# Two-layer modulated step with convolution, gated state heads and projections

A Trainium2 kernel in Tile, and a series of changes to it. Each change is traced through the code, then its result is given.

The kernel runs two layers over 384 tokens held as 16 chunks of 128 features. TensorE does the projections as three float32r products per chunk, from weight halves that ScalarE rounds to `hi` and VectorE or GpSimd reduces to `lo`, while DMA queues stream `w32` tiles. `mod_job` computes the modulation of a chunk, and its generator `finish`, which `phase("v")` and `phase("p")` advance between matmul slots, calls `make_hn` to build the normalised input. Accumulators sit in PSUM pools, with four banks under tag `pg`; their evictions wait in `pending` and `slot` pops them. The code writes every engine's queue itself, guided by modelled clocks, and Tile supplies the semaphores and gives each tile its slot at its first write.

## The inputs

The reference program's inputs, by name, type and shape:

~~~text
x_prompt: float32 [1, 128, 2048]
x_sample: float32 [1, 256, 2048]
state_delta: float32 [1, 2, 2, 8, 128, 128]
c: float32 [1, 2048]
c_ctx: float32 [2048]
w_mod: float32 [2, 2048, 6144]
b_mod: float32 [2, 6144]
norm_g: float32 [2, 2048]
w_in: float32 [2, 2048, 11296]
conv_a_w: float32 [2, 31, 1024]
conv_a_b: float32 [2, 1024]
ln_a_g: float32 [2, 1024]
ln_a_b: float32 [2, 1024]
w_pa: float32 [2, 1024, 2048]
conv_qkv_w: float32 [2, 3, 3072]
a_log: float32 [2, 2, 8]
dt_bias: float32 [2, 2, 8]
head_norm_g: float32 [2, 128]
w_pb: float32 [2, 1024, 2048]
w_o: float32 [2, 2048, 2048]
final_norm_g: float32 [2048]
~~~

## The kernel

This version passes the check below. Parts that the changes do not touch are left out, as marked.

~~~python
from contextlib import ExitStack
import concourse.bass as bass
import concourse.tile as tile
from concourse import mybir
from concourse._compat import with_exitstack
F32 = mybir.dt.float32
F32R = mybir.dt.float32r
I32 = mybir.dt.int32
AF = mybir.ActivationFunctionType
ALU = mybir.AluOpType
P = 128
D = 2048
KT = D // P
NTOK = 384
NB = 3
CTX = slice(0, 128)
LAT = slice(128, 384)
DEPTH = 2
H = 8
NI = 6
CW = 31
GW = 64
EPS = 1e-6
NEG = -1.0e30
POOL = 4
OPEN = 18
WT = 5
NA = 3
DX = 7
DY = 5
DZ = 12
TP = 33
PD = 4
CX = 1
HNA = 2
MG = 0.3
WL = 1.5
SAME = 0.125
CROSS = 0.2
SLACK = 0.2
RAW_J = (6, 12)
EARLY_J = (1, 2, 4, 6, 8, 10, 11, 12, 14)
START = ("", "eeFE", "FEEE", "FEEE", "FEEE", "FEE", "FEE", "FEE", "F")
FILL = 0.0
PAR = [("norm_g", 16), ("b_mod", 48), ("conv_w", 8 * CW), ("conv_b", 8), ("ln_g", 8),
       ("ln_b", 8), ("cqkv", 24 * 3), ("hn_g", 1), ("a_log", 16), ("dt_bias", 16)]
PAR_OFF = {}
_o = 0
for _n, _w in PAR:
    PAR_OFF[_n] = (_o, _o + _w)
    _o += _w
NPAR = _o
CST = [("ident", 128), ("mask_f", 128), ("mask_b", 128), ("xmask", 64), ("hmask", 32), ("lowneg", 1), ("hsel", 2),
       ("ones", 128), ("sel32", 32), ("sel2", 2)]
CST_OFF = {}
_o = 0
for _n, _w in CST:
    CST_OFF[_n] = (_o, _o + _w)
    _o += _w
NCST = _o
@with_exitstack
def hybrid_step_kernel(ctx: ExitStack, tc: tile.TileContext, x_in, cvec, w_mod, w_modt, w_first, w_in, w_ba,
                       w_p, w_o, params, fin_g, state, consts, tris, y_out, st_out):
    nc = tc.nc
    ctx.enter_context(tc.manual_schedule())
    clock = {"pe": 0.0, "dve": 0.0, "act": 0.0, "pool": 0.0, "sp": 0.0, "dma": 0.0}
    pull = [lambda t: False]
    port = {"dve": [], "pool": []}
    booked = {}
    last = [0.0]
    def size(ap):
        n = 1
        for v in ap.shape[1:]:
            n *= v
        return n
    def region(ap):
# ... lines 77 to 82 left out
        return off // pst, off // pst + pn, off % pst, off % pst + f
    def ready(e, outs, ins):
        t = 0.0
        for aps, wr in ((ins, False), (outs, True)):
            for ap in aps:
                a, b, c, d = region(ap)
                for r in booked.get(ap.tensor.name, ()):
                    if r[0] < b and a < r[1] and r[2] < d and c < r[3]:
                        for fin, eng in ((r[4], r[5]), (r[6], r[7]))[:2 if wr else 1]:
                            if eng == e:
                                fin += SAME if e in ("dve", "act", "pool") else -1.0
                            else:
                                fin += CROSS
                            t = max(t, fin)
        return t
    def port_free(e, t):
        for a, b in port["pool" if e == "dve" else "dve"]:
            if a <= t < b:
                return b
        return t
    def on_port(e, ins):
        return e == "pool" or not any(x.tensor.name.startswith(("pm", "pg", "px")) for x in ins)
    def book(e, cost, outs, ins, latency=0.0):
# ... lines 106 to 126 left out
        return fin
    def aps(*a):
        return [x for x in a if isinstance(x, bass.AP)]
    def act(out, in_, func, **k):
        rows_ = aps(k.get("scale"), k.get("bias"))
        c = (0.05 if in_.tensor.name.startswith("p") else 0.093) + 0.093 * len(rows_) + size(in_) * 0.834e-3
        book("act", c, [out] + aps(k.get("accum_out")), [in_] + rows_)
        return nc.scalar.activation(out, in_, func, **k)
    array = [(128, True, True)]
    def mm_(out, lhsT, rhs, start, stop):
        n = size(rhs)
        rows_, cols = lhsT.shape[0], size(lhsT)
        if rhs.dtype == F32R:
            c = (n + 32) / 2400.0
        elif rows_ == 128 and cols == 128:
            c = max(n, 120) / 600.0 + 0.01
        elif rows_ == 128:
            c = n / 2400.0 + 0.01
        else:
            c = 0.03 if rows_ == 32 else 0.05
        shape = (rows_, cols > 32, cols > 64)
        if shape != array[0]:
            c += 0.1
            array[0] = shape
        book("pe", c, [out], [lhsT, rhs])
        return nc.tensor.matmul(out, lhsT, rhs, start=start, stop=stop)
    def transpose(out, in_):
        book("pe", 0.11, [out], [in_])
        nc.tensor.transpose(out, in_, ident)
    filler = []
    filling = [False]
    def one_fill():
        while filler:
            filling[0] = True
            try:
                return next(filler[0]) != "wait"
            except StopIteration:
                filler.pop(0)
            finally:
                filling[0] = False
        return False
    def vec(f, rate=1.04e-3, e="dve", base=0.069):
        def g(**k):
            row = aps(k.get("scalar"), k.get("scalar1"))
            ins = aps(k.get("in0"), k.get("in1"), k.get("in_")) + row
            outs = [k["out"]] + aps(k.get("accum_out"))
            def start():
                t = max(ready(e, outs, ins), clock[e])
                return port_free(e, t) if on_port(e, ins) else t
# ... lines 176 to 191 left out
    pset = vec(lambda out, value: nc.gpsimd.memset(out, value), 1e-3, "pool", 0.05)
    def dma(out, in_, q="sp", after=0.0):
        eng = {"sp": nc.sync, "act": nc.scalar, "pool": nc.gpsimd}[q]
        t = clock[q] = max(clock[q], ready(q, [out], [in_]), after)
        n = 1
        for v in out.shape:
            n *= v
        fin = t + n * 4 / 250e3
        if n >= 16384 and in_.tensor.name.startswith("in_"):
            fin = clock["dma"] = max(clock["dma"], t) + n * 4 / 365e3
        book(q, 1.0 if q == "pool" else 0.35, [out], [in_], fin - t + 2.0)
        eng.dma_start(out=out, in_=in_)
    cpool = ctx.enter_context(tc.tile_pool(name="cpool", bufs=1))
    lpool = ctx.enter_context(tc.tile_pool(name="lpool", bufs=1))
    wpool = ctx.enter_context(tc.tile_pool(name="wpool", bufs=3))
    big = ctx.enter_context(tc.tile_pool(name="big", bufs=36))
    tmp = ctx.enter_context(tc.tile_pool(name="tmp", bufs=7))
    hpool = ctx.enter_context(tc.tile_pool(name="hpool", bufs=8))
    sub = ctx.enter_context(tc.tile_pool(name="sub", bufs=1))
    sml = ctx.enter_context(tc.tile_pool(name="sml", bufs=2))
    dram = ctx.enter_context(tc.tile_pool(name="dram", bufs=1, space=bass.MemoryType.DRAM))
    ps_m = ctx.enter_context(tc.tile_pool(name="ps_m", bufs=3, space=bass.MemoryType.PSUM))
    ps_g = ctx.enter_context(tc.tile_pool(name="ps_g", bufs=4, space=bass.MemoryType.PSUM))
    ps_x = ctx.enter_context(tc.tile_pool(name="ps_x", bufs=1, space=bass.MemoryType.PSUM))
    def t2(shape, dt=F32):
        return big.tile(list(shape), dt, tag="t2", name="t2")
    def t1(shape=(P, NTOK), dt=F32):
        return tmp.tile(list(shape), dt, tag="t1", name="t1")
    def h1(shape):
        return hpool.tile(list(shape), F32, tag="h1", name="h1")
    def sm(n, shape, bufs=2):
        return sml.tile(list(shape), F32, tag=n, name=n, bufs=bufs)
    def pm():
        return ps_m.tile([P, NTOK], F32, tag="pm", name="pm")
    banks = []
    def bank_free(n):
        rs = booked.get(n, ())
        return max(max(r[4], r[6]) for r in rs) if any(r[7] for r in rs) else 1e9
    def pg(shape):
        t = ps_g.tile(list(shape), F32, tag="pg", name="pg")
        n = t.tensor.name
        if len(banks) < 4:
            banks.append(n)
        else:
            i = min(range(4), key=lambda j: bank_free(banks[j]))
            f = bank_free(banks[i])
            if f < 1e9:
                booked[n] = [[0, 128, 0, 1 << 30, f, "free", f, ""]]
            banks[i] = n
        return t
    def enough(need):
        return 4 - len(banks) + sum(bank_free(n) + CROSS <= clock["pe"] for n in banks) >= need
    def px(shape):
        return ps_x.tile(list(shape), F32, tag="px", name="px")
    def blk(ap):
        return ap.rearrange("p (b i) -> p b i", b=NB)
    cst = cpool.tile([P, NCST], F32, name="cst")
    par = [cpool.tile([P, NPAR], F32, name=f"par{l}") for l in range(DEPTH)]
    fing = cpool.tile([P, KT], F32, name="fing")
    cv = cpool.tile([P, KT, 2], F32, name="cv")
    def C(n):
        a, b = CST_OFF[n]
        return cst[:, a:b]
    def PR(l, n):
        a, b = PAR_OFF[n]
        return par[l][:, a:b]
    ident, ones = C("ident"), C("ones")
    dma(out=cv, in_=cvec, q="act")
    dma(out=cst, in_=consts, q="act")
    dma(out=par[0], in_=params[0], q="act")
    x_spill = dram.tile([KT, P, NTOK], F32, name="x_spill")
    parts = {}
    gpart = dram.tile([DEPTH * 88, P, NTOK], F32, name="gpart")
    gdram = [dram.tile([48, P], F32, name=f"gdram{l}") for l in range(DEPTH)]
    csil = cpool.tile([P, KT, 32], F32, name="csil")
    cth = cpool.tile([P, KT, 2], F32, name="cth")
    pset(out=csil, value=0.0)
    act(cth, cv, AF.Tanh, scale=0.5)
    ts(out=cv, in0=cv, scalar1=0.5, scalar2=None, op0=ALU.mult)
    stt(out=csil[:, :, 0:2], in0=cth, scalar=1.0, in1=cv, op0=ALU.add, op1=ALU.mult)
    modt = [cpool.tile([P, 48, 2], F32, name=f"modt{l}") for l in range(DEPTH)]
    amul = [cpool.tile([P, KT, 2], F32, name=f"amul{l}") for l in range(DEPTH)]
    ghalf = [cpool.tile([P, KT, 2], F32, name=f"ghalf{l}") for l in range(DEPTH)]
    cqh = [PR(l, "cqkv").rearrange("p (a b) -> p a b", b=3) for l in range(DEPTH)]
    cwh = [PR(l, "conv_w").rearrange("p (a b) -> p a b", b=CW) for l in range(DEPTH)]
    def halve(l):
        for n in ("cqkv", "conv_w", "ln_g", "ln_b"):
            ts(out=PR(l, n), in0=PR(l, n), scalar1=0.5, scalar2=None, op0=ALU.mult)
    halves = []
    dma_at, conv_at, low_at = [0], [0], [0]
    NW32, LA = 3, 2
    def need_dma(n):
        while dma_at[0] < min(n, len(halves)):
            h = halves[dma_at[0]]
            h["w"] = wpool.tile([P, 8, P], F32, tag="w32", name="w32", bufs=NW32)
            i = dma_at[0]
            for a, b, src in h["src"] if isinstance(h["src"], list) else ((0, 8, h["src"]),):
                dma(out=h["w"][:, a:b, :], in_=src, after=halves[i - NW32]["freed"] if i >= NW32 else 0.0)
            dma_at[0] += 1
    def convert(h):
        h["hi"] = wpool.tile([P, 8, P], F32R, tag="whi", name="whi", bufs=LA + 1)
        h["lo"] = wpool.tile([P, 8, P], F32R, tag="wlo", name="wlo", bufs=LA + 1)
        act(h["hi"], h["w"], AF.Copy)
    def low_part(h):
        f = ptt if h["pool"] else tt
        f(out=h["lo"], in0=h["w"], in1=h["hi"].bitcast(F32), op=ALU.subtract)
        h["free"] = True
        h["freed"] = clock["pool" if h["pool"] else "dve"] + CROSS
    lowering = [False]
    def next_low():
        h = halves[low_at[0]]
        low_at[0] += 1
        lowering[0] = True
        low_part(h)
        lowering[0] = False
    def one_low(t):
        if low_at[0] >= conv_at[0] or lowering[0] or halves[low_at[0]]["pool"]:
            return False
        h = halves[low_at[0]]
        if port_free("dve", max(clock["dve"], ready("dve", [h["lo"]], [h["w"], h["hi"]]))) >= t - SLACK:
            return False
        next_low()
        return True
    pull[0] = one_low
    def low_parts():
        while low_at[0] < conv_at[0]:
            next_low()
    hold = [True]
    def weights(cur):
        while not hold[0] and conv_at[0] < min(cur + LA + 1, len(halves)):
            i = conv_at[0]
            if i >= NW32 and not halves[i - NW32].get("free"):
                break
            need_dma(i + 1)
            if i > cur and ready("act", [], [halves[i]["w"]]) > max(clock["act"], clock["pe"]) + CX:
                break
            convert(halves[i])
            conv_at[0] += 1
            if i <= cur:
                next_low()
        n = dma_at[0]
        while n < len(halves) and n < conv_at[0] + NW32 and (n < NW32 or halves[n - NW32].get("free")):
            n += 1
        need_dma(n)
    def mm3(acc, h, i, pair, first, last):
        hi, lo = h["hi"][:, i, :], h["lo"][:, i, :]
        mm_(acc, hi, pair[:, 0, :], start=first, stop=False)
        mm_(acc, hi, pair[:, 1, :], start=False, stop=False)
        mm_(acc, lo, pair[:, 0, :], start=False, stop=last)
    def split(pair, src, hi_act=True, lo_eng=None):
        if hi_act:
            act(pair[:, 0, :], src, AF.Copy)
        else:
            vcopy(out=pair[:, 0, :], in_=src)
        (lo_eng or tt)(out=pair[:, 1, :], in0=src, in1=pair[:, 0, :].bitcast(F32), op=ALU.subtract)
    tasks = []
    def spawn(gen, wait=0):
        t = [gen, wait, "v", 1]
        tasks.append(t)
        return t
    def phase(ph):
        for t in list(tasks):
            if t[2] != ph:
                continue
            if ph == "p" and (clock["pe"] < t[1] or not enough(t[3])):
                continue
            if ph == "v" and t[1] > 0:
                t[1] -= 1
                if t[1] > 0:
                    continue
            last[0] = 0.0
            try:
                r = next(t[0])
            except StopIteration:
                tasks.remove(t)
                continue
            matrix = isinstance(r, str)
            t[2] = "p" if matrix else "v"
            t[1] = max(last[0], clock["dve"], clock["act"]) + MG if matrix else (r or 1)
            t[3] = int(r[1:] or 1) if matrix else 1
    def settle(done):
        while not done():
            while one_fill():
                pass
            phase("v")
            clock["pe"] += 1.0
            for e in ("dve", "act"):
                clock[e] = max(clock[e], clock["pe"])
            if low_at[0] < len(halves):
                weights(at_half[0])
                low_parts()
            phase("p")
    def fill():
        while clock["dve"] < clock["pe"] + FILL and one_fill():
            pass
    pending = []
    at_half = [-1]
    evicting = [iter(())]
    def finish_eviction():
        for _ in evicting[0]:
            pass
        evicting[0] = ()
    def flush():
        finish_eviction()
        while pending:
            for _ in pending.pop(0)() or ():
                pass
    def free_bank():
        while len(banks) == 4 and min(map(bank_free, banks)) >= 1e9 and (pending or evicting[0]):
            finish_eviction()
            evicting[0] = (pending.pop(0)() if pending else None) or ()
    def slot(cur, mms):
        phase("v")
        finish_eviction()
        while len(pending) > PD:
            for _ in pending.pop(0)() or ():
                pass
        g = evicting[0] = iter((pending.pop(0)() if pending else None) or ())
        next(g, None)
        low_parts()
        if cur is not None:
            at_half[0] = cur
            weights(cur)
        load_mods()
        next(g, None)
        mms()
        fill()
        phase("p")
    def mod_job(l, cs):
        w = []
        def load(n):
            for a in ((0, 3, 6), (9, 12, 15))[n]:
                b = min(a + 3, KT)
                t = t2([P, 3, 2, P])
                dma(out=t[:, 0:b - a], in_=w_mod[cs[0]][:, a:b])
                w.append(t)
        def run():
            free_bank()
            v = pg([P, 2, P])
            def mms(a=0, b=KT):
                for k in range(a, b):
                    g = 32 * (k % 4)
                    mm_(v[g:g + 32], csil[:, k, :], w[k // 3][:, k % 3], start=(k < 4), stop=(k >= 12))
            if cs[0]:
                slot(last_half[0], mms)
            else:
                for a in range(0, KT, 3):
                    slot(last_half[0], lambda a=a: mms(a, min(a + 3, KT)))
            live[0] -= 6
            spawn(finish(v))
        def finish(v):
            vs = t1([P, 2, P])
            act(vs, v, AF.Copy)
            yield "p"
            o = pg([P, 2, P])
            for i in range(2):
                transpose(o[:, i, :], vs[:, i, :])
            yield
            k = cs[0]
            m = modt[l][:, k:k + 17:16, :]
            vsum(out=m, in_=o.rearrange("p i (g c) -> p i c g", g=4)[:, :, 0:2, :], axis=mybir.AxisListType.X, op=ALU.add)
            tt(out=m, in0=m, in1=PR(l, "b_mod")[:, k:k + 17:16].unsqueeze(2).to_broadcast([P, 2, 2]), op=ALU.add)
            stt(out=amul[l][:, k, :], in0=modt[l][:, 16 + k, :], scalar=1.0,
                in1=PR(l, "norm_g")[:, k:k + 1].to_broadcast([P, 2]), op0=ALU.add, op1=ALU.mult)
            while "v" not in rs_x:
                yield
            make_hn(l, k)
            live[0] += 1 - (k % 2)
            yield "p"
            ba_mm(k)
            hn_done.add(k)
        return {"w": w, "load": [lambda n=n: load(n) for n in range(2)], "run": run}
    live = [KT // 2 + 1]
    last_half = [-1]
    loads, n_loads = [], [0]
    def load_mods(n=0):
        while n_loads[0] < len(loads) and (
                n_loads[0] < n or live[0] + 3 <= TP and clock["dma"] < clock["pe"] + (DX if n_loads[0] < DZ else DY)):
            loads[n_loads[0]]()
            n_loads[0] += 1
            live[0] += 3
    hn_done = set()
    mod_done = set()
    def mod_rows(groups):
# ... lines 476 to 478 left out
        def load(i):
            if i < len(todo):
                kh, l, c = todo[i]
                tiles[i] = sub.tile([P, 1024], F32, tag="ax", name="wm", bufs=NA)
# ... lines 483 to 498 left out
        part = lpool.tile([P, 48, 2, 4], F32, tag="part", name="part", bufs=1)
        junk = px([P, 512])
        for i, (kh, l, c) in enumerate(todo):
# ... lines 502 to 515 left out
            for gl, c0, n in groups:
                if kh == 1 and (l, c) == (gl, c0 + n - 1):
# ... lines 518 to 526 left out
                    mod_done.add((l, c0))
    def sumsq(dst, src, first, eng):
        if first:
            act(dst, src, AF.Square)
        else:
            s = t1()
            act(s, src, AF.Square)
            eng(out=dst, in0=dst, in1=s, op=ALU.add)
    def rsqrt(x, tag, n=NB):
# ... lines 536 to 545 left out
        return y
    def rows(acc, n, out, more=None):
        s = pg([P, NB])
        for b in range(NB):
            mm_(s[:, b:b + 1], blk(acc)[:, b, :], ones[:, 0:1], start=True, stop=more is None)
            if more is not None:
                mm_(s[:, b:b + 1], blk(more)[:, b, :], ones[:, 0:1], start=False, stop=True)
        yield
        m = sm("rm", [P, NB])
        ts(out=m, in0=s, scalar1=1.0 / n, scalar2=EPS, op0=ALU.mult, op1=ALU.add)
        r = rsqrt(m, "rr")
        yield "p"
        o = pg([P, NB, P])
        for b in range(NB):
            transpose(o[:, b, :], r[:, b:b + 1].to_broadcast([P, P]))
        yield
        out.append(t1())
        rs_x["ps"] = o.rearrange("p b i -> p (b i)")
        act(out[0], rs_x["ps"], AF.Copy)
    def now(gen):
        for _ in gen:
            pass
    hn = [None] * KT
    xt = [None] * KT
    xpair = [None] * (KT // 2)
    acc_x = {}
    rs_x = {}
    def load_x0():
        big_x = []
        for k2 in range(KT // 2):
            x = t2([P, 2, NTOK])
            dma(out=x, in_=x_in[2 * k2:2 * k2 + 2].rearrange("k p n -> p k n"))
            xt[2 * k2], xt[2 * k2 + 1] = x[:, 0, :], x[:, 1, :]
            big_x.append(x)
        acc = t2([P, 2, NTOK])
        for k in range(0, KT, 2):
            x = big_x[k // 2]
            s = t2([P, 2, NTOK]) if k else acc
            act(s, x, AF.Square)
            if k:
                tt(out=acc, in0=acc, in1=s, op=ALU.add)
        acc_x["v"], acc_x["more"] = acc[:, 0, :], acc[:, 1, :]
    ba = {}
    raw, open_next = {}, []
    def make_raws():
        while (1, 0) not in mod_done:
            yield
        for k in range(8):
            while xt[k] is None:
                yield
            h = t1([P, NTOK + 2])
            for s, sl in ((0, CTX), (1, LAT)):
                act(h[:, sl], xt[k][:, sl], AF.Copy, scale=amul[1][:, k, s:s + 1])
            vcopy(out=h[:, NTOK:], in_=modt[1][:, k, :])
            raw[k] = t2([P, 2, NTOK + 2], F32R)
            split(raw[k], h, False, ptt)
            yield
    def load_ba(l):
        ba["w"] = t2([P, KT, 32])
        dma(out=ba["w"], in_=w_ba[l])
    def make_hn(l, k, lo_eng=ptt):
        if k == 0:
            if l:
                load_ba(l)
            ba["ps"] = px([P, NTOK])
        u, h = t1(), t1()
        for s, sl in ((0, CTX), (1, LAT)):
            stt(out=u[:, sl], in0=xt[k][:, sl], scalar=amul[l][:, k, s:s + 1], in1=rs_x["ps" if l else "v"][:, sl],
                op0=ALU.mult, op1=ALU.mult)
            act(h[:, sl], u[:, sl], AF.Identity, bias=modt[l][:, k, s:s + 1])
        hn[k] = t2([P, 2, NTOK], F32R)
        if hold[0]:
            hold[0] = False
            weights(-1)
            split(hn[k], h, False, tt)
            low_parts()
        else:
            split(hn[k], h, False, lo_eng)
    def ba_mm(k):
        if k % 4 < 3:
            return
        for half in range(2):
            for i in range(k - 3, k + 1):
                g = 32 * (i % 4)
                mm_(ba["ps"][g:g + 32, :], ba["w"][:, i, :], hn[i][:, half, :].bitcast(F32),
                    start=(i < 4 and half == 0), stop=(i >= 12 and half == 1))
    gd = {}
    def gates_small(l):
        bas = t1()
        act(bas, ba["ps"], AF.Copy)
        tri = t2([P, 6, P])
        dma(out=tri, in_=tris)
        yield "p"
        tok = pg([P, NB, 32])
        for b in range(NB):
            mm_(tok[:, b, :], blk(bas)[:, b, :], C("sel32"), start=True, stop=True)
        yield
        def hdb(t):
            return t.rearrange("p (h d b) -> p b d h", h=H, d=2)
        def L(n):
            return lpool.tile([P, 48], F32, tag=n, name=n, bufs=1)
# ... lines 647 to 674 left out
        ea = lpool.tile([P, 16], F32, tag="ea", name="ea", bufs=1)
# ... lines 676 to 689 left out
        def dhb(t):
            return t.rearrange("p (h d b) -> p d h b", h=H, d=2)
# ... lines 692 to 703 left out
        gts = lpool.tile([48, P], F32, tag="gts", name="gts", bufs=1)
# ... lines 705 to 708 left out
        gd["layer"] = l
    def conv3(l, ps, ci, out):
        c = cqh[l]
        y = t1()
# ... lines 713 to 723 left out
    def head_stats(l, hd):
# ... lines 725 to 762 left out
        hd["dec"] = dec
    def head_prep(hd, vs):
        while "dec" not in hd:
            yield
# ... lines 767 to 783 left out
    def invert(l, hd):
        NF = 3
# ... lines 786 to 796 left out
        dd = dram.tile([NI, P, 16], F32, tag="dd", name="dd", bufs=2)
        dma(out=dd.rearrange("n p j -> p n j"), in_=dc)
        yield 2
        NS = 8 * NI
        ax = sub.tile([NS, 16, 16], F32, tag="ax", name="ax", bufs=NA)
        dma(out=ax, in_=dd.rearrange("n (g i) j -> (n g) i j", g=8))
        pset(out=ax.rearrange("p i j -> p (i j)")[:, 0:256:17], value=1.0)
        for j in range(15):
            n, m = 15 - j, j + 1
            o = sub.tile([NS, 64], F32, tag="o", name="o", bufs=1)
# ... lines 807 to 810 left out
        dx = dram.tile([NS, 16, 16], F32, tag="dx", name="dx", bufs=2)
# ... lines 812 to 818 left out
        U = [h1([P, NF, P]) for _ in range(2)]
# ... lines 820 to 834 left out
        def diag(q):
            return slice(32 * q, 32 * q + 32)
# ... lines 837 to 863 left out
        def A(d, n):
            return ap[d][:, n, 0, :]
        def part(p):
            return slice(64 * p, 64 * p + 32), slice(64 * p + 32, 64 * p + 64), slice(64 * p, 64 * p + 64)
# ... lines 868 to 912 left out
    def col(n, h, d, b):
        c = 6 * h + 3 * d + b
        return gd[n][:, c:c + 1]
# ... lines 916 to 927 left out
        def vnew(rhs, blocks):
            p = pg([P, 2, P])
            for d, b in blocks:
                mm_(p[:, d, :], U[d][:, b, :], rhs[d], start=True, stop=True)
            return p
# ... lines 933 to 941 left out
        def update(k, blocks):
            p = pg([P, 2, P])
            for d, b in blocks:
                mm_(p[:, d, :], kv[:, 0, b, :], k[:, d, :], start=True, stop=True)
            return p
# ... lines 947 to 1016 left out
    def layer(l):
        L = []
# ... lines 1019 to 1021 left out
        def main(src, handler):
            def run(hs, at):
                acc = pm()
                for q in range(4):
                    def mms(q=q):
                        for k in range(4 * q, 4 * q + 4):
                            mm3(acc, hs[k // 8], k % 8, hn[k], k == 0, k == KT - 1)
                    slot(at + q // 2, mms)
                pending.append(lambda: handler(acc))
            return {"src": [src[:, 0:8, :], src[:, 8:16, :]], "run": run}
        rooms, more, in_h1 = [8], [], set()
        def room(c):
            if rooms[0]:
                rooms[0] -= 1
                in_h1.add(c)
                return h1([P, NTOK])
            if not more:
                t = t2([P, 2, NTOK])
                live[0] += 1
                more.extend([t[:, 0, :], t[:, 1, :]])
            return more.pop()
        def early_job(spans):
            def run(hs, at):
                n0, todo = 0, []
                for c, k0, k1 in spans:
                    todo += [(c, k, n0 + k - k0, k == k0, k == k1 - 1) for k in range(k0, k1)]
                    n0 += k1 - k0
                accs = {}
                for q in range(2):
                    def mms(q=q):
                        for c, k, n, a, b in todo[4 * q:4 * q + 4]:
                            if a:
                                free_bank()
                                accs[c] = pg([P, NTOK])
                            mm3(accs[c], hs[0], n, hn[k], a, b)
                    slot(at, mms)
                    for c, k, n, a, b in todo[4 * q:4 * q + 4]:
                        if b:
                            pending.append(lambda c=c, k=k: keep(c, k + 1, accs[c]))
            def keep(c, k, acc):
                if c in parts:
                    tt(out=parts[c], in0=parts[c], in1=acc, op=ALU.add)
                else:
                    parts[c] = room(c)
                    act(parts[c], acc, AF.Copy)
                if k == 8:
                    rooms[0] += c in in_h1
                    dma(out=gpart[c], in_=parts.pop(c), q="pool")
            n0, src = 0, []
            for c, k0, k1 in spans:
# ... lines 1072 to 1074 left out
        def raw_job(c):
            def run(hs, at):
                acc = pg([P, NTOK + 2])
                for q in range(4):
                    def mms(q=q):
                        for k in (2 * q, 2 * q + 1):
                            mm3(acc, hs[0], k, raw[k], k == 0, k == 7)
                    slot(at, mms)
                pending.append(lambda: spawn(keep(acc)) and None)
# ... lines 1084 to 1094 left out
        def late_gates(j):
            cs = [56 + j, 72 + j]
            def run(hs, at):
                for w in range(2):
                    acc = pm()
                    sg[j, w] = t1()
                    dma(out=sg[j, w], in_=gpart[88 * l + cs[w]])
                    for q in range(2):
                        def mms(q=q):
                            for k in range(4 * q, 4 * q + 4):
                                mm3(acc, hs[w], k, hn[8 + k], k == 0, k == 7)
                        slot(at + w, mms)
                    pending.append(lambda w=w, acc=acc: end(w, acc))
            def end(w, acc):
                t = sg[j, w]
                tt(out=t, in0=acc, in1=t, op=ALU.add)
                act(t, t, AF.Tanh, scale=0.5)
            return {"src": [w_in[l, c][:, 8:16, :] for c in cs], "run": run}
        def head(h, vs):
            yield from head_prep(hds[h], blk(vs))
            yield from invert(l, hds[h])
# ... lines 1116 to 1120 left out
        def on_k(h):
            def f(ps):
                hds[h] = {"h": h, "kq": t2([P, NB, 2, P])}
                yield from conv3(l, ps, 8 + h, hds[h]["kq"][:, :, 0, :])
            return f
        def on_q(h):
            def f(ps):
                yield from conv3(l, ps, h, hds[h]["kq"][:, :, 1, :])
                spawn(head_stats(l, hds[h]), 1)
            return f
        def on_v(h):
            def f(ps):
                vs = t1()
                yield from conv3(l, ps, 16 + h, blk(vs))
                spawn(head(h, vs), 1)
            return f
        def on_glu(t):
            def f(ps):
                st["th"] = t1()
                act(st["th"], ps, AF.Tanh, scale=0.5)
            return f
        def on_val(t):
            def f(ps):
                x = t1()
                stt(out=x, in0=st["th"], scalar=1.0, in1=ps, op0=ALU.add, op1=ALU.mult)
# ... lines 1146 to 1151 left out
        def conv31(t, x, y):
# ... lines 1153 to 1177 left out
            if t == order[0]:
                st["sum"] = tmp.tile([P, NTOK], F32, tag="acc", name="lnsum", bufs=1)
# ... lines 1180 to 1183 left out
        def lnorm():
# ... lines 1185 to 1192 left out
            acc = tmp.tile([P, NTOK], F32, tag="acc", name="lnsum", bufs=1)
# ... lines 1194 to 1213 left out
        ua, ob = [None] * 8, [None] * 8
        def silu_times(ps, other, dst, t):
            y, th = t1(), t1()
            act(y, ps, AF.Copy, scale=0.5)
# ... lines 1218 to 1230 left out
        def on_z(t):
            return lambda ps: silu_times(ps, lambda: ont[t], ob, t)
        def on_az(t):
            return lambda ps: silu_times(ps, lambda: cu[t] if t < st["ln_done"] else None, ua, t)
# ... lines 1235 to 1240 left out
        def first_half(i):
            def run(hs, at):
                if i == 0:
                    st["acc"] = [pm(), pm(), pm(), pg([P, NTOK])]
                for q in range(2):
                    k = 2 * i + q
                    if l == 0:
                        settle(lambda: k in hn_done)
                    else:
                        settle(lambda: "open" in st)
                        if k + HNA < KT:
                            make_hn(l, k + HNA)
                    def mms(k=k, q=q):
                        if l:
                            ba_mm(k)
                        for n in range(4):
                            mm3(st["acc"][n], hs[0], 4 * q + n, hn[k], k == 0, k == KT - 1)
                    slot(at, mms)
                if i == 7:
                    spawn(gates_small(l))
                    fs = [on_glu(order[0]), on_val(order[0]), on_k(0), on_q(0)]
                    for n in range(4):
                        pending.append(lambda n=n: fs[n](st["acc"][n]))
# ... lines 1264 to 1282 left out
        def on_gate(j, which):
            def f(ps):
                sg[j, which] = t1()
                act(sg[j, which], ps, AF.Tanh, scale=0.5)
            return f
        def split_mg(k):
            mh[k] = t2([P, 2, NTOK], F32R)
            split(mh[k], mg[k], lo_eng=ptt if k % 4 == 1 else None)
        def merge(j):
            def run(hs, at):
                accs = [pm(), pm()]
                for q in range(4):
                    def mms(q=q):
                        src = ua if q < 2 else ob
                        settle(lambda: all(src[4 * (q % 2) + k] is not None for k in range(4)))
                        for k in range(4):
                            kk = 4 * (q % 2) + k
                            mm3(accs[q // 2], hs[q // 2], kk, src[kk], kk == 0, kk == 7)
                    if q == 3:
                        pending.append(lambda: one(accs[0]))
                    if j == KT - 1:
                        for k in ((0, 1, 2), (3, 4, 5), (6, 7, 8), (9, 10, 11))[q]:
                            split_mg(k)
                    slot(at + q // 2, mms)
                pending.append(lambda: two(accs[1]))
# ... lines 1308 to 1329 left out
        def outp(j):
            def run(hs, at):
                if j == 0:
                    settle(lambda: (l, 32) in mod_done)
                if j % 2 == 0:
                    st["x"] = t2([P, 2, NTOK])
                    src = x_in if l == 0 else x_spill
                    dma(out=st["x"], in_=src[j:j + 2].rearrange("k p n -> p k n"))
                xp = st["x"]
                if l == DEPTH - 1 and j == KT - 1:
                    return close(hs, at, xp)
                a = pm()
                for q in range(4):
                    def mms(q=q):
                        for k in range(4 * q, 4 * q + 4):
                            mm3(a, hs[k // 8], k % 8, mh[k], k == 0, k == KT - 1)
                    slot(at + q // 2, mms)
                pending.append(lambda: resid(a, xp))
            def resid(a, xp):
# ... lines 1349 to 1353 left out
                if j == 0:
                    acc_x["v"] = tmp.tile([P, NTOK], F32, tag="acc", name="accx", bufs=1)
# ... lines 1356 to 1368 left out
            def close(hs, at, xp):
# ... lines 1370 to 1372 left out
                for s, sl in ((0, CTX), (1, LAT)):
                    a = pm()
                    for q in range(4):
                        def mms(q=q):
                            for k in range(4 * q, 4 * q + 4):
                                mm3(a[:, sl], hs[k // 8], k % 8, mh[k][:, :, sl], k == 0, k == KT - 1)
# ... lines 1379 to 1386 left out
                for g in gens:
                    now(g)
            def finish(s, sl, a):
                xo, c0, nb = xt[j], sl.start // P, (sl.stop - sl.start) // P
                stt(out=xo[:, sl], in0=a[:, sl], scalar=ghalf[l][:, j, s:s + 1], in1=xo[:, sl],
                    op0=ALU.mult, op1=ALU.add)
                sq = t1()
                act(sq[:, sl], xo[:, sl], AF.Square)
                act(xo[:, sl], xo[:, sl], AF.Copy, scale=fing[:, j:j + 1])
                yield
                t = pg([P, nb])
                for b in range(nb):
                    for n, v in enumerate((acc_x["v"], sq)):
                        mm_(t[:, b:b + 1], blk(v)[:, c0 + b, :], ones[:, 0:1], start=n == 0, stop=n == 1)
                m = sm("rm", [P, NB])
                ts(out=m[:, 0:nb], in0=t, scalar1=1.0 / D, scalar2=EPS, op0=ALU.mult, op1=ALU.add)
                r = rsqrt(m[:, 0:nb], "rr", nb)
                yield
                o = pg([P, nb, P])
                for b in range(nb):
                    transpose(o[:, b, :], r[:, b:b + 1].to_broadcast([P, P]))
                rs = o.rearrange("p b i -> p (b i)")
                far = t1()
                if s:
                    act(far[:, sl], rs, AF.Copy)
                for n, i in enumerate((0, 3, 1, 2, 6, 4, 5, 7) if s else range(8)):
                    pool = s and i in (3, 6)
                    for k in (2 * i, 2 * i + 1):
                        (ptt if pool else tt)(out=xt[k][:, sl], in0=xt[k][:, sl], in1=far[:, sl] if pool else rs,
                                              op=ALU.mult)
                    dma(out=y_out[2 * i:2 * i + 2][:, :, sl].rearrange("k p n -> p k n"), in_=xpair[i][:, :, sl],
                        q="act" if s and n % 2 else "sp")
                    if n == 3 and not s:
                        yield
            def store(xp):
                yield
                dma(out=x_spill[j - 1:j + 1].rearrange("k p n -> p k n"), in_=xp)
            return {"src": [w_o[l, j][:, 0:8, :], w_o[l, j][:, 8:16, :]], "run": run, "ease": j > 0}
        for j in range(KT):
            L.append(outp(j))
        return first, L, (open_layer if l else early_job), raw_job
    def rows_task():
        rs, more = [], acc_x.pop("more", None)
        yield "p"
        while ready("pe", [], aps(acc_x["v"], more)) > clock["pe"]:
            yield "p"
        yield from rows(acc_x["v"], D, rs, more)
        rs_x["v"] = rs[0]
    (f0, l0, early_job, _), (f1, l1, open_layer, raw_job) = layer(0), layer(1)
    cs = [56 + 16 * which + j for j in EARLY_J for which in range(2)]
    at = {c: 0 for c in cs}
    def next_spans(top):
        spans, left = [], 8
        while left:
            begun = [c for c in cs if 0 < at[c] < 8]
            fresh = [c for c in cs if at[c] == 0 and len(begun) < OPEN]
            c = max(begun + fresh[:1], key=lambda c: min(top, 8) - at[c])
            n = min(left, min(top, 8) - at[c])
            spans.append((c, at[c], at[c] + n))
            at[c] += n
# ... lines 1447 to 1457 left out
    seq += start + l0
    l0[55]["after"] = lambda: filler.append(mod_rows([(0, 32, 16), (1, 0, 32)]))
    raws = [raw_job(56 + 16 * w + j) for j in RAW_J for w in range(2)]
    seq += raws + f1 + l1
    l1[55]["after"] = lambda: filler.append(mod_rows([(1, 32, 16)]))
    open_next.append(open_layer)
    easy = 0
    for j in seq:
        j["h"] = [{"src": s, "pool": False} for s in j["src"]]
        if j.get("ease") and POOL:
            easy += 1
            j["h"][-1]["pool"] = easy % POOL == 0
        j["at"] = len(halves)
        halves.extend(j["h"])
    loads.extend(f for j in mods for f in j["load"])
    load_x0()
    load_mods(2)
    need_dma(2)
    load_mods(4)
    load_ba(0)
    spawn(rows_task())
    n_mod = 0
    for j in start:
        last_half[0] = j["at"] - 1
        while n_mod < KT:
            load_mods(2 * n_mod + 2)
            t_mod = ready("pe", [], mods[n_mod]["w"])
            t_job = 1e9 if n_mod < j["top"] else max(
                ready("pe", [], [hn[k]]) if k in hn_done else clock["pe"] + WT for k in range(j["top"]))
            if t_mod > max(t_job, clock["pe"]):
                break
            mods[n_mod]["run"]()
            n_mod += 1
        settle(lambda: len(hn_done) >= j["top"])
        j["run"](j["h"], j["at"])
    assert n_mod == KT
    halve(0)
    dma(out=par[1], in_=params[1])
    dma(out=fing, in_=fin_g)
    l0[55]["before"] = lambda: halve(1)
    for j in seq[len(start):]:
        if j is raws[0]:
            settle(lambda: len(raw) == 8)
        if "before" in j:
            j["before"]()
        j["run"](j["h"], j["at"])
        if "after" in j:
            j["after"]()
def _consts():
    import numpy as np
    i = np.arange(P)
    c = np.zeros((P, NCST), np.float32)
    def put(n, v):
        a, b = CST_OFF[n]
        c[:, a:b] = v
    put("ident", np.eye(P))
    q, e, cc = i[:, None] // 32, np.arange(64)[None] // 32, np.arange(64)[None] % 32
    put("xmask", e == q % 2)
# ... lines 1516 to 1522 left out
    put("sel32", np.tile(np.eye(32), (4, 1)))
# ... lines 1524 to 1541 left out
def _chunks(w, n):
    import numpy as np
    d, k, m = w.shape
    return np.ascontiguousarray(w.reshape(d, k // P, P, m // n, n).transpose(0, 3, 2, 1, 4))
def _lay_out(a):
    import numpy as np
    def ch(v, *rest):
        return np.swapaxes(v.reshape(DEPTH, -1, P), 1, 2)
# ... lines 1550 to 1580 left out
def kernel(**inputs):
# ... lines 1582 to 1587 left out
    for n, v in laid.items():
        arrays[f"in_{n}_dram"] = v
        args.append(nc.dram_tensor(f"in_{n}_dram", v.shape, mybir.dt.from_np(v.dtype), kind="ExternalInput").ap())
    for i, shape in enumerate(((KT, P, NTOK), (DEPTH, 2, H, P, P))):
        args.append(nc.dram_tensor(f"out_{i}_dram", shape, F32, kind="ExternalOutput").ap())
# ... lines 1593 to 1598 left out
~~~

## The check

Each version is built for the chip and then run in the instruction-level simulator with its race detector on. The run must end, and the outputs must be finite and agree with the reference within bounds. A version can fail by a data race (a PSUM bank conflict among them), a semaphore race, a deadlock, NaN or inf, wrong values, a read of memory that it has not written, or a refusal by the build. The simulator fills memory that was never written with NaN and refuses most reads of bytes that still belong to an earlier tile. Tile gives a tile its slot at its first write; tiles of one tag take their slots in the order in which the code first writes them, while other ready work may be reordered; a deadlock over slots is found when the kernel is built.

## Change 1, to the kernel above

~~~diff
--- before.py
+++ after.py
@@ -316,9 +316,8 @@
     def low_parts():
         while low_at[0] < conv_at[0]:
             next_low()
-    hold = [True]
     def weights(cur):
-        while not hold[0] and conv_at[0] < min(cur + LA + 1, len(halves)):
+        while conv_at[0] < min(cur + LA + 1, len(halves)):
             i = conv_at[0]
             if i >= NW32 and not halves[i - NW32].get("free"):
                 break
@@ -377,15 +376,11 @@
             clock["pe"] += 1.0
             for e in ("dve", "act"):
                 clock[e] = max(clock[e], clock["pe"])
-            if low_at[0] < len(halves):
-                weights(at_half[0])
-                low_parts()
             phase("p")
     def fill():
         while clock["dve"] < clock["pe"] + FILL and one_fill():
             pass
     pending = []
-    at_half = [-1]
     evicting = [iter(())]
     def finish_eviction():
         for _ in evicting[0]:
@@ -396,21 +391,16 @@
         while pending:
             for _ in pending.pop(0)() or ():
                 pass
-    def free_bank():
-        while len(banks) == 4 and min(map(bank_free, banks)) >= 1e9 and (pending or evicting[0]):
-            finish_eviction()
-            evicting[0] = (pending.pop(0)() if pending else None) or ()
     def slot(cur, mms):
         phase("v")
         finish_eviction()
         while len(pending) > PD:
             for _ in pending.pop(0)() or ():
                 pass
-        g = evicting[0] = iter((pending.pop(0)() if pending else None) or ())
+        g = evicting[0] = (pending.pop(0)() if pending else None) or iter(())
         next(g, None)
         low_parts()
         if cur is not None:
-            at_half[0] = cur
             weights(cur)
         load_mods()
         next(g, None)
@@ -426,17 +416,12 @@
                 dma(out=t[:, 0:b - a], in_=w_mod[cs[0]][:, a:b])
                 w.append(t)
         def run():
-            free_bank()
             v = pg([P, 2, P])
-            def mms(a=0, b=KT):
-                for k in range(a, b):
+            def mms():
+                for k in range(KT):
                     g = 32 * (k % 4)
                     mm_(v[g:g + 32], csil[:, k, :], w[k // 3][:, k % 3], start=(k < 4), stop=(k >= 12))
-            if cs[0]:
-                slot(last_half[0], mms)
-            else:
-                for a in range(0, KT, 3):
-                    slot(last_half[0], lambda a=a: mms(a, min(a + 3, KT)))
+            slot(last_half[0], mms)
             live[0] -= 6
             spawn(finish(v))
         def finish(v):
@@ -614,13 +599,7 @@
                 op0=ALU.mult, op1=ALU.mult)
             act(h[:, sl], u[:, sl], AF.Identity, bias=modt[l][:, k, s:s + 1])
         hn[k] = t2([P, 2, NTOK], F32R)
-        if hold[0]:
-            hold[0] = False
-            weights(-1)
-            split(hn[k], h, False, tt)
-            low_parts()
-        else:
-            split(hn[k], h, False, lo_eng)
+        split(hn[k], h, False, lo_eng)
     def ba_mm(k):
         if k % 4 < 3:
             return
@@ -1051,7 +1030,6 @@
                     def mms(q=q):
                         for c, k, n, a, b in todo[4 * q:4 * q + 4]:
                             if a:
-                                free_bank()
                                 accs[c] = pg([P, NTOK])
                             mm3(accs[c], hs[0], n, hn[k], a, b)
                     slot(at, mms)
@@ -1472,9 +1450,9 @@
     loads.extend(f for j in mods for f in j["load"])
     load_x0()
     load_mods(2)
-    need_dma(2)
+    load_ba(0)
+    need_dma(1)
     load_mods(4)
-    load_ba(0)
     spawn(rows_task())
     n_mod = 0
     for j in start:
~~~

The change drops `hold`, `free_bank` and the weight work in `settle`, issues each `mod_job`'s matmuls in one slot, and moves `load_ba(0)` ahead of `need_dma(1)`. Two things are to be checked: whether every `pg` tile taken in `mod_job` and `early_job` replaces a tile whose last read is already written, and whether each half's `hi` and `lo` are written before `mm3` reads them.

`ps_g` has four banks, and `banks` is the code's list of their holders. Take an early job of eight one-chunk spans A0 to A7, each the first of its column, with an older `finish` waiting in "p". Its first `mms` fills the banks. The next `slot` pops A0 only, so for A5, A6 and A7 every `bank_free` is 1e9 and `min` overwrites index 0 three times. The list keeps A7 and three of A1 to A4. A following `v` overwrites index 0, its `slot` pops A1 to A4, and `enough`, which needs one free bank, can count three. The real slots belong to A5, A6, A7 and `v`, all unread.

`phase("p")` then writes `o = pg([P, 2, P])` and its transposes. The next `phase("v")` writes `vsum` on `o` and `make_hn`, whose `act` needs that sum. `act(vs, v, AF.Copy)` and A5's `keep` stand behind it on ScalarE, a strict FIFO by the Trainium skill's PSUM page.

For the halves, `low_parts()` and `weights(cur)` precede `mms()`, so `hi` and `lo` are written in time. The circle of transposes, `vsum`, `act`, evictions and bank stays closed.

Verdict: it deadlocks.

Result: the version deadlocked.

~~~text
DeadlockException: Deadlock detected!
Tile pg_454 (needed by I-455, InstMatmult from kernel.py::155) is waiting for a slot of tag 'pg' (without tag= or offset=, a tile's tag is its name) of pool 'ps_g' (bufs=4); all of that tag's slots are held by pg_413, pg_417, pg_421, pg_431.
If the tiles on a line above must be live at the same time, raise bufs= for their tag or give some of them another tag.
  line 1571, in kernel: with tile.TileContext(nc) as tc:
~~~

## Change 2, to the kernel above

~~~diff
--- before.py
+++ after.py
@@ -316,9 +316,8 @@
     def low_parts():
         while low_at[0] < conv_at[0]:
             next_low()
-    hold = [True]
     def weights(cur):
-        while not hold[0] and conv_at[0] < min(cur + LA + 1, len(halves)):
+        while conv_at[0] < min(cur + LA + 1, len(halves)):
             i = conv_at[0]
             if i >= NW32 and not halves[i - NW32].get("free"):
                 break
@@ -367,14 +366,14 @@
                 continue
             matrix = isinstance(r, str)
             t[2] = "p" if matrix else "v"
-            t[1] = max(last[0], clock["dve"], clock["act"]) + MG if matrix else (r or 1)
+            t[1] = (last[0] or max(clock["dve"], clock["act"])) + MG if matrix else (r or 1)
             t[3] = int(r[1:] or 1) if matrix else 1
     def settle(done):
         while not done():
             while one_fill():
                 pass
             phase("v")
-            clock["pe"] += 1.0
+            clock["pe"] += 0.25
             for e in ("dve", "act"):
                 clock[e] = max(clock[e], clock["pe"])
             if low_at[0] < len(halves):
@@ -428,15 +427,11 @@
         def run():
             free_bank()
             v = pg([P, 2, P])
-            def mms(a=0, b=KT):
-                for k in range(a, b):
+            def mms():
+                for k in range(KT):
                     g = 32 * (k % 4)
                     mm_(v[g:g + 32], csil[:, k, :], w[k // 3][:, k % 3], start=(k < 4), stop=(k >= 12))
-            if cs[0]:
-                slot(last_half[0], mms)
-            else:
-                for a in range(0, KT, 3):
-                    slot(last_half[0], lambda a=a: mms(a, min(a + 3, KT)))
+            slot(last_half[0], mms)
             live[0] -= 6
             spawn(finish(v))
         def finish(v):
@@ -455,7 +450,7 @@
                 in1=PR(l, "norm_g")[:, k:k + 1].to_broadcast([P, 2]), op0=ALU.add, op1=ALU.mult)
             while "v" not in rs_x:
                 yield
-            make_hn(l, k)
+            make_hn(l, k, tt if k < 2 else ptt)
             live[0] += 1 - (k % 2)
             yield "p"
             ba_mm(k)
@@ -614,13 +609,7 @@
                 op0=ALU.mult, op1=ALU.mult)
             act(h[:, sl], u[:, sl], AF.Identity, bias=modt[l][:, k, s:s + 1])
         hn[k] = t2([P, 2, NTOK], F32R)
-        if hold[0]:
-            hold[0] = False
-            weights(-1)
-            split(hn[k], h, False, tt)
-            low_parts()
-        else:
-            split(hn[k], h, False, lo_eng)
+        split(hn[k], h, False, lo_eng)
     def ba_mm(k):
         if k % 4 < 3:
             return
@@ -1472,9 +1461,9 @@
     loads.extend(f for j in mods for f in j["load"])
     load_x0()
     load_mods(2)
-    need_dma(2)
+    load_ba(0)
+    need_dma(1)
     load_mods(4)
-    load_ba(0)
     spawn(rows_task())
     n_mod = 0
     for j in start:
~~~

The change removes `hold`, issues each `mod_job`'s matmuls in one slot, loads `ba["w"]` earlier, alters clock steps, and uses `tt` in `make_hn` for the first two chunks. Two things are to be checked: whether `w32`, `whi` and `wlo` slots converted before the first `make_hn` are reused only after their last readers, and whether the new `t2` first-write order leaves every tile a slot.

`weights` stops at `min(cur + LA + 1, len(halves))`, so it converts no half beyond cur + 2. `whi` and `wlo` have `LA + 1`, three, slots: half i takes over from half i - 3, at most cur - 1, whose `mm3` matmuls stand in earlier slots. Before the first job cur is -1, so only halves 0 and 1 convert and no `whi` or `wlo` slot is reused. `settle` passes `at_half[0]`, the cur of the last slot. A `w32` slot is reloaded only when `halves[n - NW32].get("free")` holds, which `low_part` sets after the second and last read of `h["w"]`. Both reuses follow their readers.

`load_x0` first writes eight input tiles, one sum and seven squares, 16 in all. `load_mods(2)` adds six, `load_ba(0)` one and `load_mods(4)` six: 29 of the 36 `t2` slots, so the earlier `ba["w"]` needs no release. Later, `mms` writes all sixteen matmuls that read a job's six tiles before `live[0] -= 6`, so this decrement frees no slot whose readers are unwritten. Both `free_bank` calls remain.

Verdict: it passes the check.

Result: the version passed the check.

## Change 3, on top of change 2

~~~diff
--- before.py
+++ after.py
@@ -1040,7 +1040,6 @@
                     def mms(q=q):
                         for c, k, n, a, b in todo[4 * q:4 * q + 4]:
                             if a:
-                                free_bank()
                                 accs[c] = pg([P, NTOK])
                             mm3(accs[c], hs[0], n, hn[k], a, b)
                     slot(at, mms)
@@ -1415,11 +1414,9 @@
             L.append(outp(j))
         return first, L, (open_layer if l else early_job), raw_job
     def rows_task():
-        rs, more = [], acc_x.pop("more", None)
+        rs = []
         yield "p"
-        while ready("pe", [], aps(acc_x["v"], more)) > clock["pe"]:
-            yield "p"
-        yield from rows(acc_x["v"], D, rs, more)
+        yield from rows(acc_x["v"], D, rs, acc_x.pop("more", None))
         rs_x["v"] = rs[0]
     (f0, l0, early_job, _), (f1, l1, open_layer, raw_job) = layer(0), layer(1)
     cs = [56 + 16 * which + j for j in EARLY_J for which in range(2)]
~~~

The change takes `free_bank` out of `early_job` and lets `rows_task` issue its matmuls without waiting until its inputs are modelled as ready. Two things are to be checked: whether each `accs[c]` from `pg` replaces a tile whose eviction is already written, and whether the matmuls in `rows`, placed earlier in the queue, wait on nothing that needs later matrix work.

In an early job of eight one-chunk spans, each the first of its column, A0 to A3 fill the four `ps_g` banks. The second `slot` pops only A0, so A5, A6 and A7 find every bank unread and overwrite index 0 of `banks` each time. The list keeps A7 and three of A1 to A4. The next `mod_job` calls `free_bank`, which stops once one listed tile has a reader, and `v` takes that entry. Its `slot` drains `pending` to `PD`, 4, and pops A4. Two listed tiles now look free, while the real slots belong to A5, A6, A7 and `v`, all unread.

An older `finish` held in "p" passes `enough` and writes transposes into `o`. They wait for a bank; `vsum` waits for them; `act` in the following `make_hn` waits for `vsum`. A5's `keep` and `act(vs, v, AF.Copy)` come later on ScalarE's in-order queue.

At the start the matmuls of `rows` read `ones` and the sums of squares that `load_x0` wrote before `spawn(rows_task())`, which rest on input DMAs and on no matrix work. They hold nothing up; the bank circle among PE, VectorE and ScalarE cannot open.

Verdict: it deadlocks.

Result: the version deadlocked.

~~~text
DeadlockException: Deadlock detected!
Tile pg_448 (needed by I-449, InstMatmult from kernel.py::155) is waiting for a slot of tag 'pg' (without tag= or offset=, a tile's tag is its name) of pool 'ps_g' (bufs=4); all of that tag's slots are held by pg_407, pg_411, pg_415, pg_426.
If the tiles on a line above must be live at the same time, raise bufs= for their tag or give some of them another tag.
  line 1579, in kernel: with tile.TileContext(nc) as tc:
~~~

## Change 4, on top of change 2

~~~diff
--- before.py
+++ after.py
@@ -366,25 +366,21 @@
                 continue
             matrix = isinstance(r, str)
             t[2] = "p" if matrix else "v"
-            t[1] = (last[0] or max(clock["dve"], clock["act"])) + MG if matrix else (r or 1)
+            t[1] = max(last[0], clock["dve"], clock["act"]) + MG if matrix else (r or 1)
             t[3] = int(r[1:] or 1) if matrix else 1
     def settle(done):
         while not done():
             while one_fill():
                 pass
             phase("v")
-            clock["pe"] += 0.25
+            clock["pe"] += 1.0
             for e in ("dve", "act"):
                 clock[e] = max(clock[e], clock["pe"])
-            if low_at[0] < len(halves):
-                weights(at_half[0])
-                low_parts()
             phase("p")
     def fill():
         while clock["dve"] < clock["pe"] + FILL and one_fill():
             pass
     pending = []
-    at_half = [-1]
     evicting = [iter(())]
     def finish_eviction():
         for _ in evicting[0]:
@@ -409,7 +405,6 @@
         next(g, None)
         low_parts()
         if cur is not None:
-            at_half[0] = cur
             weights(cur)
         load_mods()
         next(g, None)
@@ -450,7 +445,7 @@
                 in1=PR(l, "norm_g")[:, k:k + 1].to_broadcast([P, 2]), op0=ALU.add, op1=ALU.mult)
             while "v" not in rs_x:
                 yield
-            make_hn(l, k, tt if k < 2 else ptt)
+            make_hn(l, k)
             live[0] += 1 - (k % 2)
             yield "p"
             ba_mm(k)
~~~

The change stops `settle` from converting weights, removes `at_half`, restores the 1.0 clock step and the `max` task delay, and returns `make_hn` to its default engine. Two things are to be checked: whether `slot` alone leaves `hi` and `lo` of the current half written before `mm3` reads them, and whether every `settle` condition is reached without weight work inside its loop.

`slot` calls `low_parts()`, then `weights(cur)`, then `mms()`. The first writes `lo` for every half already converted and sets its `free`. In `weights` a half with i at most cur cannot leave by the `CX` test, which requires `i > cur`. The other break needs `halves[i - NW32]` not free, yet that half lies below `conv_at[0]` and has just been lowered. Such a half gets `convert` and, under `if i <= cur:`, `next_low()` at once. Every half up to cur therefore has `hi` and `lo` written before `mm3`, with no help from `settle`.

The start loop settles on `hn_done`. The chain to `hn_done.add(k)` is `act(vs, v, AF.Copy)`, two transposes, `vsum`, `make_hn` and `ba_mm`; it reads `w_mod` tiles, `xt`, `rs_x` and `ba["w"]`, and never `h["w"]`, `hi` or `lo`. `outp` waits for `mod_done`, which the filler sets through `one_fill()`. Each pass runs both phases and adds 1.0 to `clock["pe"]`, which carries it past the fixed `t[1]`. `enough` counts `pg` readers, and weight work books none. The other printed conditions test `st`, `raw`, `ua` and `ob`, and `weights` and `low_parts` write none of them. The conditions do not depend on the removed lines.

Verdict: it passes the check.

Result: the version passed the check.
